# A change to a kernel

A Trainium2 kernel in Tile for eight cores. Each change is traced through the code before it is run; then its result is given, and at the end why.

## The inputs

From the reference program:

~~~python
D_MODEL = 2048
BATCH = 1
SEQ = 512
DEPTH = 1
GRID_W = 64
HEAD_DIM = 128
MIX_WIDTH = D_MODEL
NA_WIDTH = MIX_WIDTH // 2
DA_WIDTH = MIX_WIDTH - NA_WIDTH
NA_HEADS = NA_WIDTH // HEAD_DIM
DA_HEADS = DA_WIDTH // HEAD_DIM
DA_QK_DIM = HEAD_DIM // 2
NA_WIN_ROWS_MAX = 8
NA_WIN_COLS = 16
T5_BUCKETS = 32
T5_MAX_DIST = 128
D_FF = -(-8 * D_MODEL // (3 * 256)) * 256
Q_BLOCK = 128
EPS = 1e-6
PROJ_WIDTH = 3 * NA_WIDTH + 2 * DA_HEADS * 2 * DA_QK_DIM + DA_WIDTH
kernel_name = "hybrid_na_diffattn_adaln_block"
_drawn_inputs = setup_float32
def setup_float32(seed: int = 0) -> dict:
    key = jax.random.key(0)
    ks = jax.random.split(key, 20)
    f32 = jnp.float32
    D = D_MODEL
    nrm = lambda k, shape, s: jax.random.normal(k, shape, f32) * s
    return {
        "x": nrm(ks[0], (BATCH, SEQ, D), 1.0),
        "c": nrm(ks[1], (BATCH, D), 1.0),
        "w_ada": nrm(ks[2], (DEPTH, D, 6 * D), 0.5 * D ** -0.5),
        "b_ada": nrm(ks[3], (DEPTH, 6 * D), 0.01),
        "norm1_g": 1.0 + nrm(ks[4], (DEPTH, D), 0.02),
        "w_in": nrm(ks[5], (DEPTH, D, PROJ_WIDTH), D ** -0.5),
        "na_rpb": nrm(ks[6], (DEPTH, NA_HEADS, 2 * NA_WIN_ROWS_MAX - 1, 2 * NA_WIN_COLS - 1), 0.5),
        "na_out_g": 1.0 + nrm(ks[7], (DEPTH, NA_WIDTH), 0.02),
        "da_lambda": nrm(ks[8], (DEPTH, 4, DA_QK_DIM), 0.1),
        "da_subln_g": 1.0 + nrm(ks[9], (DEPTH, HEAD_DIM), 0.02),
        "t5_table": nrm(ks[10], (T5_BUCKETS, DA_HEADS), 0.5),
        "w_out": nrm(ks[11], (DEPTH, MIX_WIDTH, D), MIX_WIDTH ** -0.5),
        "norm2_g": 1.0 + nrm(ks[12], (DEPTH, D), 0.02),
        "w_gate": nrm(ks[13], (DEPTH, D, D_FF), D ** -0.5),
        "w_up": nrm(ks[14], (DEPTH, D, D_FF), D ** -0.5),
        "w_down": nrm(ks[15], (DEPTH, D_FF, D), D_FF ** -0.5),
        "final_g": 1.0 + nrm(ks[16], (D,), 0.02),
    }
def setup_float32(seed=0):
    import zlib
    import numpy as np
    out = dict(_drawn_inputs(seed))
    spreads = {}
    factors = {'b_ada': 3.978,
     'norm1_g': 8.0,
     'na_out_g': 8.0,
     'da_lambda': 5.745,
     'da_subln_g': 8.0,
     't5_table': 2.825,
     'norm2_g': 8.0,
     'final_g': 2.906}
    for name, (base, spread) in spreads.items():
        noise = np.random.default_rng([zlib.crc32(name.encode()), seed]).standard_normal(out[name].shape)
        drawn = base * np.exp(spread * noise) if base else spread * noise
        out[name] = __import__('jax').numpy.asarray(drawn.astype(out[name].dtype))
    for name, factor in factors.items():
        out[name] = (out[name] * factor).astype(out[name].dtype)
    return out
def setup_inputs():
    return {k: jnp.asarray(v).astype(jnp.bfloat16) for k, v in setup_float32(0).items()}
~~~

## The kernel

This version passes the check below. Parts that the changes do not touch are left out, as marked.

~~~python
import concourse.bass as bass
from concourse import mybir
BF = mybir.dt.bfloat16
HF = mybir.dt.float16
F32 = mybir.dt.float32
AF = mybir.ActivationFunctionType
OP = mybir.AluOpType
AX = mybir.AxisListType
EPS = 1e-6
NEG = -1.0e30
ALL = ("core_a", "core_b", "hbm")
T5_STARTS = [(-511, 15), (-90, 14), (-63, 13), (-45, 12), (-31, 11), (-22, 10), (-15, 9), (-11, 8),
             (-7, 7), (-6, 6), (-5, 5), (-4, 4), (-3, 3), (-2, 2), (-1, 1), (0, 0), (1, 17), (2, 18),
             (3, 19), (4, 20), (5, 21), (6, 22), (7, 23), (8, 24), (12, 25), (16, 26), (23, 27),
             (32, 28), (46, 29), (64, 30), (91, 31), (512, -1)]
def input_shard_spec():
    return {
        "na_rpb": (None, ALL, None, None),
        "na_out_g": (None, ALL),
        "t5_table": (None, ALL),
        "w_out": (None, None, ALL),
        "norm2_g": (None, ALL),
        "w_gate": (None, None, ALL),
        "w_up": (None, None, ALL),
        "w_down": (None, None, ALL),
        "final_g": (ALL,),
    }
def kernel(tc, ins, outs):
    nc = tc.nc
    V, S, G, T, Y = nc.vector, nc.scalar, nc.gpsimd, nc.tensor, nc.sync
# ... lines 31 to 34 left out
    def dep(a, b, sync=True):
        if not sync:
            return
        tc.add_manual_dep(a.ins, b.ins.name, mybir.DependencyInfo(
            mybir.DependencyClass.Sync if sync else mybir.DependencyClass.NoSync,
            mybir.DependencyReason.DATA), reason="order")
    queue = []
    def load(dst, src, depth=4, after=None):
        i = Y.dma_start(out=dst, in_=src)
        if len(queue) >= depth:
            dep(i, queue[-depth])
        if after is not None:
            dep(i, after)
        queue.append(i)
        return i
    PEo = tc.manual_schedule()
    with (tc.sbuf_pool(name="sb", bufs=1) as sb,
          tc.psum_pool(name="ps", bufs=1) as ps,
          tc.tile_pool(name="dr", bufs=1, space=bass.MemoryType.DRAM) as dr,
          PEo):
        NB = {"pj": 3, "sc": 2, "tr": 2, "mi": 1}
        def bank(shape, dt, name, tag="mi"):
            return ps.tile(shape, dt, name=name, tag=tag, bufs=NB[tag])
        MA = sb.tile([128, 8, 2], F32, name="MA")
        MB = sb.tile([128, 8, 2], F32, name="MB")
        M2 = sb.tile([128, 8, 4], F32, name="M2")
        ODA = sb.tile([128, 8, 512], BF, name="ODA", tag="r6", bufs=2)
        ONA = sb.tile([128, 8, 512], BF, name="ONA", tag="r6", bufs=2)
        SNA = sb.tile([128, 512], BF, name="SNA")
        X2R = sb.tile([128, 2, 8, 2, 256], BF, name="X2R", tag="r7", bufs=1)
        S2R = sb.tile([128, 2, 256], BF, name="S2R")
        arena = sb.tile([128, 12736], BF, name="arena", tag="r5", bufs=1)
        apos = [0]
        def at(n, dt=HF):
            o = apos[0]
            apos[0] += n
            assert apos[0] <= 12736
            return arena[:, o:o + n].bitcast(dt)
        with tc.collective(replica_groups=cores, sems=14, stream="one",
                           shared_outs=[MA[:], MB[:], M2[:], ODA[:], ONA[:], SNA[:], X2R[:], S2R[:]]) as c1:
            S.preload_act_table_set("natural_log_exp_and_others")
            epsc = sb.tile([128, 1], F32, name="epsc")
            V.memset(epsc[:], EPS)
            def rsqrt(dst, src, scale=1.0, bias=None, tmp=None):
                tmp = dst if tmp is None else tmp
                S.activation(tmp, src, AF.Ln, scale=scale, bias=epsc[:] if bias is None else bias)
                S.activation(dst, tmp, AF.Exp, scale=-0.5)
            def gather(cc, k, dst, src, pat="R p f -> S p R f"):
                inc = cc.remote_dma_broadcast_einops(dst, src, remote_sem=cc.sems[k], repeat=pat)
                cc.wait_inc(cc.sems[k], inc, acquire=[dst])
            cg = sb.tile([32, 128], BF, name="cg")
            S.dma_start(out=cg[0:16, :], in_=ins["c"][0].rearrange("(k p) -> k p", p=128))
            S.dma_start(out=cg[16:32, :], in_=ins["norm1_g"][0].rearrange("(k p) -> k p", p=128))
            trow = sb.tile([1, 32], BF, name="trow")
            S.dma_start(out=trow[:], in_=ins["t5_table"][:, :].rearrange("a b -> b a"))
            grow = sb.tile([4, 128], BF, name="grow")
            rp = sb.tile([15, 31], BF, name="rp")
# ... lines 92 to 94 left out
            brow = sb.tile([2, 256], BF, name="brow")
            brow2 = sb.tile([4, 256], BF, name="brow2")
            ad1 = [sb.tile([128, 16, 256], BF, name=f"ad1{s}", tag="r4", bufs=2) for s in range(2)]
            winv = ins["w_in"][0].rearrange("(k p) f -> p k f", p=128)
            SEG = [3072, 4096, 5120, 0, 1024, 2048]
            wi = sb.tile([128, 16, 6, 128], BF, name="wi", tag="r1", bufs=1)
            def load_wi(k0, k1, segs, after=None):
                for s in segs:
                    load(wi[:, k0:k1, s, :], winv[:, k0:k1, bass.ds(pid * 128 + SEG[s], 128)],
                         after=after if s == segs[0] else None)
            def load_ad1(s, h, after=None):
                load(ad1[s][:, 8 * h:8 * h + 8], wav[:, 8 * h:8 * h + 8, bass.ds(poff + 1024 * s, 256)], after=after)
            mps = {}
            xa = sb.tile([128, 4, 2048], BF, name="xa", tag="r2", bufs=2)
            xn = sb.tile([128, 4, 2048], HF, name="xn", tag="r2", bufs=2)
# ... lines 110 to 119 left out
            onesb = sb.tile([128, 128], BF, name="onesb")
            V.memset(onesb[:], 1.0)
            ident = sb.tile([128, 128], BF, name="ident")
            G.affine_select(out=ident[:], in_=onesb[:], pattern=[[-1, 128]], compare_op=OP.is_equal, fill=0.0,
                            base=0, channel_multiplier=1)
            id16 = sb.tile([128, 128], HF, name="id16")
# ... lines 126 to 128 left out
            flip = sb.tile([128, 128], BF, name="flip")
            G.affine_select(out=flip[:], in_=onesb[:], pattern=[[1, 128]], compare_op=OP.is_equal, fill=0.0,
                            base=-127, channel_multiplier=1)
            onef = sb.tile([128, 1], F32, name="onef")
            V.memset(onef[:], 1.0)
            rows_ = {}
            PB = sb.tile([15, 48], BF, name="PB")
            V.memset(PB[:], NEG)
            def rowsum(k, dst, sq_, n, nm, perm=None):
                pr = bank([128, n], F32, "pr" + nm, "tr")
                for j in range(len(sq_)):
                    T.matmul(pr[:], lhsT=onesb[:], rhs=sq_[j], start=(j == 0), stop=(j == len(sq_) - 1))
                row = sb.tile([1, n], BF, name="row" + nm, tag="row", bufs=1)
                if perm is None:
                    rows_[nm] = S.copy(out=row[:], in_=pr[0:1])
                else:
                    o_, i_ = row[:].rearrange("p (r h c) -> p r h c", r=8, h=8), pr[0:1].rearrange("p (h r c) -> p r h c", r=8, h=8)
                    V.tensor_copy(out=o_[:, 0:4], in_=i_[:, 0:4])
                    S.copy(out=o_[:, 4:8], in_=i_[:, 4:8])
                gather(c1, k, dst, row[:], "R p f -> S (R p) f")
            def spread(nm, rows, n):
                pb_ = bank([128, n], F32, "pb" + nm, "tr")
                T.matmul(pb_[:], lhsT=onesb[:], rhs=rows, start=True, stop=True)
                return pb_
            def gemv(dst, w, c0, k0=0, k1=16):
                for k in range(k0, k1):
                    T.matmul(dst, lhsT=w[:, k, c0:c0 + 128], rhs=cs[:, k:k + 1], start=(k == 0), stop=(k == 15))
            Fd = dr.tile([1, 1024], BF, name="Fd")
            Pd = dr.tile([15, 48], BF, name="Pd")
            EB = dr.tile([16, 15, 32], BF, name="EB")
            EA = dr.tile([2, 8, 15, 16], BF, name="EA")
# ... lines 160 to 162 left out
            BX = at(384, BF)
            BB, BA = BX[:, 0:256], BX[:, 256:384]
# ... lines 165 to 181 left out
            a1 = sb.tile([128, 16], F32, name="a1")
            def mod1(s):
                M = (MA, MB)[s]
                pm = bank([128, 2], F32, f"pm{s}")
                for h in range(2):
                    gemv(pm[:, h:h + 1], ad1[s], 128 * h)
                mp = sb.tile([128, 2], F32, name=f"mp{s}")
                mps[s] = V.tensor_tensor(out=mp[:], in0=pm[:], in1=bc1[:, :, s], op=OP.add)
                gather(c1, s, M[:], mp[:])
            def modulate(s):
                M = (MA, MB)[s]
                if s == 1:
                    mod_gain(s)
                for k in range(8):
                    kt = 8 * s + k
                    sh = M[:, k // 2, (k % 2):(k % 2) + 1]
                    if k % 4 == 3:
                        S.activation(xT[:, kt], xT[:, kt], AF.Identity, scale=a1[:, kt:kt + 1], bias=sh)
                    else:
                        V.tensor_scalar(out=xT[:, kt], in0=xT[:, kt], scalar1=a1[:, kt:kt + 1], scalar2=sh,
                                        op0=OP.mult, op1=OP.add)
            def mod_gain(s):
                M = (MA, MB)[s]
                V.scalar_tensor_tensor(out=a1[:, 8 * s:8 * s + 8], in0=M[:, 4:8, :].rearrange("p a b -> p (a b)"), scalar=1.0,
                                       in1=gn1[:, 8 * s:8 * s + 8], op0=OP.add, op1=OP.mult)
            xT = sb.tile([128, 16, 512], HF, name="xT", tag="r3", bufs=1)
            ms = sb.tile([128, 4, 2], F32, name="ms")
            rx = sb.tile([128, 4], F32, name="rx")
            CA = 1152
            def x_stat(t):
                S.activation(xn[:, t, 0:CA], xa[:, t, 0:CA], AF.Square, scale=2048.0 ** -0.5, accum_out=ms[:, t, 0:1])
                V.tensor_tensor_reduce(out=xn[:, t, CA:2048], in0=xa[:, t, CA:2048], in1=xa[:, t, CA:2048],
                                       scale=1.0 / 2048, scalar=EPS, op0=OP.mult, op1=OP.add, accum_out=ms[:, t, 1:2])
            def x_rs(t):
                rsqrt(rx[:, t:t + 1], ms[:, t, 0:1], bias=ms[:, t, 1:2])
            def x_tr(t):
                x_sc(t)
                x_tp(t)
            def x_sc(t):
                V.tensor_scalar(out=xn[:, t], in0=xa[:, t], scalar1=rx[:, t:t + 1], scalar2=None, op0=OP.mult)
            def x_tp(t, hs=(0, 1)):
                for h in hs:
                    pt = bank([128, 8, 128], HF, f"pt{t}{h}", (("tr", "sc"), ("tr", "sc"), ("pj", "pj"), ("pj", "sc"))[t][h])
                    for k in range(8):
                        T.transpose(pt[:, k], xn[:, t, (8 * h + k) * 128:(8 * h + k + 1) * 128], id16[:])
                    xp.append(pt)
            def x_ev(t):
                V.tensor_copy(out=xT[:, 0:8, 128 * t:128 * t + 128], in_=xp[2 * t][:])
                S.copy(out=xT[:, 8:16, 128 * t:128 * t + 128], in_=xp[2 * t + 1][:])
            xp = []
            def warm(n, nm):
                pw = bank([128, 512], F32, "pw" + nm)
                for _ in range(n):
                    T.matmul(pw[:], lhsT=ident[:], rhs=xa[:, 0, 0:512], start=True, stop=True)
            x_stat(0)
            warm(3, "0")
            pc = bank([128, 32], BF, "pc")
            T.transpose(pc[:], cg[:], ident[0:32, 0:32])
            x_rs(0)
            x_tr(0)
            x_stat(1)
            ec = sb.tile([128, 16], F32, name="ec")
            S.activation(ec[:], pc[:, 0:16], AF.Exp, scale=-1.0)
            V.tensor_scalar(out=ec[:], in0=ec[:], scalar1=1.0, scalar2=None, op0=OP.add)
            V.reciprocal(out=ec[:], in_=ec[:])
            cs = sb.tile([128, 16], HF, name="cs")
            V.tensor_tensor(out=cs[:], in0=pc[:, 0:16], in1=ec[:], op=OP.mult)
            gn1 = sb.tile([128, 16], F32, name="gn1")
            V.tensor_copy(out=gn1[:], in_=pc[:, 16:32])
            Fr = sb.tile([1, 1024], BF, name="Fr", tag="row", bufs=1)
            for (s0, b), (s1, _) in zip(T5_STARTS[:-1], T5_STARTS[1:]):
                G.tensor_copy(out=Fr[:, s0 + 511:s1 + 511], in_=trow[:, b:b + 1].to_broadcast([1, s1 - s0]))
            G.memset(Fr[:, 1023:1024], 0.0)
            x_rs(1)
# ... lines 256 to 261 left out
            for h in range(2):
                T.matmul(pb1[:, h], lhsT=brow[:, 128 * h:128 * h + 128], rhs=ident[0:2, 0:2], start=True, stop=True)
            x_sc(2)
            warm(1, "2")
            x_tp(2, (0,))
            bc1 = sb.tile([128, 2, 2], F32, name="bc1")
# ... lines 268 to 278 left out
            lamt = sb.tile([128, 4, 64], BF, name="lamt")
            Y.dma_start(out=lamt[:].rearrange("p a b -> p (a b)"),
                        in_=ins["da_lambda"][:, :, :].rearrange("o a b -> o (a b)").to_broadcast([128, 256]))
            Y.dma_start(out=grow[0:2], in_=ins["norm2_g"][0].rearrange("(k p) -> k p", p=128))
            Y.dma_start(out=grow[2:3], in_=ins["na_out_g"][:, :])
# ... lines 284 to 289 left out
            xo = sb.tile([128, 4, 256], BF, name="xo", tag="xo")
            ad2 = [sb.tile([128, 16, 512], BF, name="ad2a", tag="ffa"), sb.tile([128, 16, 256], BF, name="ad2b", tag="ffb")]
            def load_ad2(t, j, s):
                for h in range(2):
                    load(t[:, 8 * h:8 * h + 8, 256 * j:256 * j + 256], wav[:, 8 * h:8 * h + 8, bass.ds(pid * 256 + 2048 * s, 256)])
# ... lines 295 to 301 left out
            tables(0)
            G.tensor_copy(out=xo[:], in_=xa[:, :, bass.ds(pidg * 256, 256)])
            x_ev(3)
            mod_gain(0)
# ... lines 306 to 308 left out
            def dk(k0, k1):
                for k in range(k0, k1):
                    T.matmul(pqd[:], lhsT=wi[:, k, 0], rhs=hT[:, k], start=(k == 0), stop=(k == 15))
                    T.matmul(pkd[:], lhsT=wi[:, k, 1], rhs=hT[:, k], start=(k == 0), stop=(k == 15))
                    for t in range(4):
                        T.matmul(pvd[:, t], lhsT=hT[:, k, 128 * t:128 * t + 128], rhs=wi[:, k, 2], start=(k == 0 and t == 0),
                                 stop=(k == 15), skip_group_check=True)
            modulate(0)
            dk(0, 4)
# ... lines 318 to 322 left out
            wo = sb.tile([128, 16, 256], BF, name="wo", tag="r4", bufs=2)
# ... lines 324 to 326 left out
            gu = [sb.tile([128, 5, 1408], BF, name=f"gu{q}", tag="r2", bufs=2) for q in range(2)]
            gu.append(sb.tile([128, 6, 1408], BF, name="gu2", tag="r1", bufs=1))
            wgv = ins["w_gate"][0].rearrange("(k p) f -> p k f", p=128)
            wuv = ins["w_up"][0].rearrange("(k p) f -> p k f", p=128)
            def load_gu(q, k0, n, depth):
                k = 5 * q + k0
                load(gu[q][:, k0:k0 + n, 0:704], wgv[:, k:k + n], depth, rows_.get("x0", rows_.get("xo0")))
                load(gu[q][:, k0:k0 + n, 704:1408], wuv[:, k:k + n], depth)
# ... lines 335 to 338 left out
            lm = sb.tile([128, 2, 64], F32, name="lm", tag="f1", bufs=3)
            lr = sb.tile([128, 2], F32, name="lr")
            V.tensor_tensor(out=lm[:], in0=lamt[:, 0:4:2], in1=lamt[:, 1:4:2], op=OP.mult)
            V.tensor_reduce(out=lr[:], in_=lm[:], axis=AX.X, op=OP.add)
            le = sb.tile([128, 2], F32, name="le")
            S.activation(le[:], lr[:], AF.Exp)
            nlam = sb.tile([128, 1], F32, name="nlam")
# ... lines 346 to 348 left out
            G.memset(qd[0:64, 1], 0.0)
            def unflip(t, c0, c1, e):
                pf = bank([128, c1 - c0], F32, f"pf{c0}", "tr")
                T.matmul(pf[:], lhsT=flip[:], rhs=t[:, c0:c1], start=True, stop=True)
                if e is V:
                    V.tensor_copy(out=t[:, c0:c1], in_=pf[:])
                else:
                    S.copy(out=t[:, c0:c1], in_=pf[:])
            dk(8, 12)
            unflip(W5, 0, 448, V)
# ... lines 359 to 366 left out
            pg = bank([128, 12], F32, "pg")
            T.matmul(pg[:, 0:4], lhsT=grow[:], rhs=ident[0:4, 0:4], start=True, stop=True)
            for h in range(2):
                T.matmul(pg[:, 4 + 4 * h:8 + 4 * h], lhsT=brow2[:, 128 * h:128 * h + 128], rhs=ident[0:4, 0:4], start=True, stop=True)
            gcol = sb.tile([128, 4], F32, name="gcol")
            bc2 = sb.tile([128, 2, 4], F32, name="bc2")
            g08 = sb.tile([128, 1], F32, name="g08")
            def gcols():
                V.tensor_copy(out=gcol[:], in_=pg[:, 0:4])
                V.tensor_copy(out=bc2[:], in_=pg[:, 4:12].rearrange("p (h s) -> p h s", h=2))
                V.tensor_scalar(out=g08[:], in0=gcol[:, 3:4], scalar1=0.8, scalar2=None, op0=OP.mult)
            aT = at(2048).rearrange("p (a b) -> p a b", a=4)
            pbuf = [[at(512) for _ in range(2)] for _ in range(2)]
            dg = [at(256).rearrange("p (a b) -> p a b", a=2) for _ in range(2)]
            od = sb.tile([128, 512], BF, name="od")
            nmx = sb.tile([128, 4, 2], F32, name="nmx")
            sm = sb.tile([128, 4, 2], F32, name="sm")
            def bias_max(s_, b, m):
                V.tensor_tensor_reduce(out=s_, in0=s_, in1=b, scale=-1.0, scalar=3.0e38, op0=OP.add, op1=OP.min, accum_out=m)
            def da_scores(qt):
                for m in range(2):
                    s_ = bank([128, 512], F32, f"sd{qt}{m}", "sc")
                    T.matmul(s_[:], lhsT=qd[:, m, 128 * qt:128 * qt + 128], rhs=kd, start=True, stop=True)
                    bias_max(s_[:], W5[:, 384 - 128 * qt:896 - 128 * qt], nmx[:, qt, m:m + 1])
                    S.activation(pbuf[m][qt % 2], s_[:], AF.Exp, scale=-1.0, bias=nmx[:, qt, m:m + 1], accum_out=sm[:, qt, m:m + 1])
            def da_diag(qt):
                d = dg[qt % 2]
                V.reciprocal(out=sm[:, qt], in_=sm[:, qt])
                V.tensor_scalar(out=d[:, 0], in0=id16[:], scalar1=sm[:, qt, 0:1], scalar2=None, op0=OP.mult)
                V.tensor_scalar(out=d[:, 1], in0=id16[:], scalar1=nlam[:], scalar2=sm[:, qt, 1:2], op0=OP.mult, op1=OP.mult)
            def da_mix(qt):
                d = dg[qt % 2]
                pt = bank([128, 4, 128], F32, f"ptd{qt}", "tr")
                first = None
                for k in range(4):
                    for m in range(2):
                        a = T.matmul(pt[:, k], lhsT=pbuf[m][qt % 2][:, 128 * k:128 * k + 128], rhs=d[:, m],
                                     start=(k == 0 and m == 0), stop=(m == 1), skip_group_check=True)
                        if first is None:
                            first = a
                        elif m == 0:
                            dep(a, first, False)
                S.copy(out=aT[:, :, 128 * qt:128 * qt + 128], in_=pt[:])
            obuf = [at(128) for _ in range(2)]
            ssd = sb.tile([128, 4], F32, name="ssd")
# ... lines 412 to 414 left out
            def da_out(qt):
                po = mi[:, 128 * (qt % 3):128 * (qt % 3) + 128]
                for k in range(4):
                    T.matmul(po, lhsT=aT[:, k, 128 * qt:128 * qt + 128], rhs=vd[:, k], start=(k == 0), stop=(k == 3),
                             skip_group_check=True)
                pos[qt] = po
            def da_sq(qt):
                S.activation(obuf[qt % 2], pos[qt], AF.Square, scale=128.0 ** -0.5, accum_out=ssd[:, qt:qt + 1])
                rsqrt(ssd[:, qt:qt + 1], ssd[:, qt:qt + 1])
            def da_fin(qt):
                ob = obuf[qt % 2]
                V.tensor_scalar(out=ob, in0=pos[qt], scalar1=ssd[:, qt:qt + 1], scalar2=None, op0=OP.mult)
            def da_tr(qt):
                ob = obuf[qt % 2]
                pt = bank([128, 128], HF, f"pto{qt}", "tr")
                T.transpose(pt[:], ob, id16[:])
                ots[qt] = pt
            def da_ev(qt):
                pt = ots[qt]
                V.tensor_scalar(out=od[:, 128 * qt:128 * qt + 128], in0=pt[:], scalar1=g08[:, 0:1], scalar2=None, op0=OP.mult)
            g1c = sb.tile([128, 2], F32, name="g1c")
            m2p = sb.tile([128, 4], F32, name="m2p")
            xTo = sb.tile([128, 2, 512], BF, name="xTo")
            mq = [(n, z) for n in (4, 5, 0, 1, 2, 3) for z in range(2)]
            def mod2(cnt):
                for _ in range(cnt):
                    n, z = mq.pop(0)
                    i, h = n // 2, n % 2
                    a, j = ((0, 0), (0, 1), (1, 0))[i]
                    gemv(pm2[:, n:n + 1], ad2[a], 256 * j + 128 * h, 8 * z, 8 * z + 8)
            def mod2_done():
                V.scalar_tensor_tensor(out=m2p[:, 0:2], in0=pm2[:, 2:4], scalar=1.0, in1=bc2[:, :, 2], op0=OP.add, op1=OP.add)
                V.tensor_tensor(out=m2p[:, 0:2], in0=m2p[:, 0:2], in1=gcol[:, 0:2], op=OP.mult)
                V.tensor_tensor(out=m2p[:, 2:4], in0=pm2[:, 4:6], in1=bc2[:, :, 1], op=OP.add)
            pqn, pkn = bank([128, 512], F32, "pqn", "pj"), bank([128, 512], F32, "pkn", "pj")
            pvn = bank([128, 512], F32, "pvn", "pj")
            kn_ = [0]
            def nk(n, which="qkv"):
                for k in range(kn_[0], kn_[0] + n):
                    for p, s, c in ((pqn, 3, "q"), (pkn, 4, "k"), (pvn, 5, "v")):
                        if c in which:
                            T.matmul(p[:], lhsT=wi[:, k, s], rhs=hT[:, k], start=(k == 0), stop=(k == 15))
                if "v" in which:
                    kn_[0] += n
# ... lines 459 to 463 left out
            def na_scores(j):
                s_ = sns[j]
                if j == 0:
                    T.matmul(s_[0:64, 0:128], lhsT=qn[:, 0:64], rhs=kn[:, 0:128], start=True, stop=True)
                    T.matmul(s_[64:128, 0:128], lhsT=qn[:, 448:512], rhs=kn[:, 384:512], start=True, stop=True)
                else:
                    T.matmul(s_[:], lhsT=qn[:, 128 * j - 64:128 * j + 64], rhs=kn[:, 128 * j - 128:128 * j + 128],
                             start=True, stop=True, skip_group_check=True)
            da_scores(0)
            gcols()
            nk(4)
            for qt in range(4):
# ... lines 476 to 488 left out
                if qt == 2:
                    gather(c1, 3, ODA[:, :, 0:256], od[:, 0:256])
                if qt < 3:
                    da_scores(qt + 1)
# ... lines 493 to 505 left out
            nmn = sb.tile([128, 4], F32, name="nmn")
            smn = sb.tile([128, 4], F32, name="smn")
            wd = [sb.tile([128, 11, 256], BF, name=f"wd{q}", tag=("r4" if q < 2 else "r6"), bufs=2) for q in range(4)]
            wdv = ins["w_down"][0]
            def load_wd(q):
                for R in (2 * q, 2 * q + 1):
                    z = R % 2
                    load(wd[q][:, 5 * z:5 * z + 5], wdv[704 * R:704 * R + 640].rearrange("(i p) f -> p i f", p=128))
                    load(wd[q][64 * z:64 * z + 64, 10], wdv[704 * R + 640:704 * R + 704])
            pnb = [at(256) for _ in range(4)]
            pTn = [at(256).rearrange("p (a b) -> p a b", a=2) for _ in range(4)]
            dgn = [at(128) for _ in range(4)]
            def na_max(j):
                w = 128 if j == 0 else 256
                bias_max(sns[j][:, 0:w], BA if j == 0 else BB, nmn[:, j:j + 1])
            def na_exp(j):
                w = 128 if j == 0 else 256
                s_ = sns[j]
                S.activation(pnb[j][:, 0:w], s_[:, 0:w], AF.Exp, scale=-1.0, bias=nmn[:, j:j + 1], accum_out=smn[:, j:j + 1])
            def na_diag(j):
                V.reciprocal(out=smn[:, j:j + 2], in_=smn[:, j:j + 2])
                for z in (j, j + 1):
                    V.tensor_scalar(out=dgn[z], in0=id16[:], scalar1=smn[:, z:z + 1], scalar2=None, op0=OP.mult)
            def na_mix(j):
                w = 128 if j == 0 else 256
                pt = bank([128, 2, 128], F32, f"ptn{j}", ("tr", "sc", "sc", "tr")[j])
                for b in range(w // 128):
                    T.matmul(pt[:, b], lhsT=pnb[j][:, 128 * b:128 * b + 128], rhs=dgn[j], start=True, stop=True)
                if j % 2 == 0:
                    V.tensor_copy(out=pTn[j][:, 0:w // 128], in_=pt[:, 0:w // 128])
                else:
                    S.copy(out=pTn[j][:, 0:w // 128], in_=pt[:, 0:w // 128])
            sqn = sb.tile([128, 512], BF, name="sqn", tag="sq", bufs=2)
            def na_out(j):
                pT = pTn[j]
                if j == 0:
                    T.matmul(pon[:, 0:64], lhsT=vn[:, 0], rhs=pT[:, 0, 0:64], start=True, stop=True)
                    T.matmul(pon[:, 448:512], lhsT=vn[:, 3], rhs=pT[:, 0, 64:128], start=True, stop=True)
                else:
                    for b in range(2):
                        T.matmul(pon[:, 128 * j - 64:128 * j + 64], lhsT=vn[:, j - 1 + b], rhs=pT[:, b],
                                 start=(b == 0), stop=(b == 1))
            xos = {}
            def xown_pe(j):
                pt = bank([128, 4, 128], BF, f"pxo{j}", "sc")
                for t in range(4):
                    T.transpose(pt[:, t], xo[:, t, 128 * j:128 * j + 128], ident[:])
                xos[j] = pt
            def xown_ev(j):
                pt = xos[j]
                rows_[f"xo{j}"] = V.tensor_copy(out=xTo[:, j], in_=pt[:].rearrange("p a b -> p (a b)"))
            base = sb.tile([128, 2, 512], F32, name="base", tag="k4")
            pmd = {}
            def da_bmm(th, j, n=8):
                if (th, j) not in pmd:
                    pmd[th, j] = [bank([128, 256], F32, f"pmd{th}{j}", "pj"), 0]
                pd, r0 = pmd[th, j]
                for R in range(r0, r0 + n):
                    T.matmul(pd[:], lhsT=wo[:, 8 + R, 128 * j:128 * j + 128], rhs=ODA[:, R, 256 * th:256 * th + 256],
                             start=(R == 0), stop=(R == 7))
                pmd[th, j][1] += n
            def da_bev(th, j):
                V.scalar_tensor_tensor(out=base[:, j, 256 * th:256 * th + 256], in0=pmd[th, j][0][:], scalar=g1c[:, j:j + 1],
                                       in1=xTo[:, j, 256 * th:256 * th + 256], op0=OP.mult, op1=OP.add)
            na_max(0)
            na_max(1)
# ... lines 572 to 581 left out
            da_bmm(0, 0, 2)
            pvt = bank([128, 4, 128], HF, "pvt", "tr")
            for b in range(4):
                T.transpose(pvt[:, b], vnT[:, 128 * b:128 * b + 128], id16[:])
# ... lines 586 to 595 left out
            onp = sb.tile([128, 512], BF, name="onp")
            pn_nat = pon[:].rearrange("p (h r c) -> p r h c", h=8, r=8)
            on_nat = onp[:].rearrange("p (r h c) -> p r h c", r=8, h=8)
            V.tensor_scalar(out=on_nat[:, 0:4], in0=pn_nat[:, 0:4], scalar1=gcol[:, 2:3], scalar2=None, op0=OP.mult)
            gather(c1, 5, ONA[:, :, 0:256], onp[:, 0:256])
            da_fin(3)
            S.activation(sqn[:], pon[:], AF.Square)
            S.activation(on_nat[:, 4:8], pn_nat[:, 4:8], AF.Copy, scale=gcol[:, 2:3])
            da_bmm(0, 1)
            pto = bank([128, 2, 128], HF, "pto23", "tr")
            for h in range(2):
                T.transpose(pto[:, h], obuf[h], id16[:])
            V.tensor_scalar(out=od[:, 256:512], in0=pto[:].rearrange("p a b -> p (a b)"), scalar1=g08[:, 0:1], scalar2=None,
                            op0=OP.mult)
            rowsum(7, SNA[0:8], [sqn[:]], 512, "n", True)
            gather(c1, 4, ODA[:, :, 256:512], od[:, 256:512])
            gather(c1, 6, ONA[:, :, 256:512], onp[:, 256:512])
            mod2(6)
            V.tensor_tensor(out=g1c[:], in0=pm2[:, 0:2], in1=bc2[:, :, 0], op=OP.add)
            xown_pe(0)
            xown_ev(0)
# ... lines 617 to 620 left out
            x2p = sb.tile([128, 2, 2, 256], BF, name="x2p")
            sqx = [sb.tile([128, 2, 256], BF, name=f"sqx{th}", tag="sq", bufs=2) for th in range(2)]
            x2ps, xg = {}, {}
            def na_proj(th, j, r0=0, r1=8):
                if r0 == 0:
                    x2ps[th, j] = bank([128, 256], F32, f"pmn{th}{j}", "pj")
                pd = x2ps[th, j]
                for R in range(r0, r1):
                    T.matmul(pd[:], lhsT=wo[:, R, 128 * j:128 * j + 128], rhs=ONA[:, R, 256 * th:256 * th + 256],
                             start=(R == 0), stop=(R == 7))
            def x2_mul(th, j):
                t_ = sb.tile([128, 256], F32, name=f"tm{th}{j}", tag="f1", bufs=3)
                V.scalar_tensor_tensor(out=t_[:], in0=x2ps[th, j][:], scalar=g1c[:, j:j + 1],
                                       in1=rn[:, 256 * th:256 * th + 256], op0=OP.mult, op1=OP.mult)
                xg[th, j] = t_
            def x2_add(th, j):
                V.tensor_tensor(out=x2p[:, th, j], in0=xg[th, j][:], in1=base[:, j, 256 * th:256 * th + 256], op=OP.add)
            def x2_sq(th, j):
                S.activation(sqx[th][:, j], x2p[:, th, j], AF.Square)
            def x2_send(th, j):
                gather(c1, 8 + 2 * th + j, X2R[:, th, :, j], x2p[:, th, j])
            def x2_sums(th):
                rowsum(12 + th, S2R[0:8, th], [sqx[th][:, 0], sqx[th][:, 1]], 256, f"x{th}")
            na_proj(0, 0, 0, 4)
            rn = sb.tile([128, 512], F32, name="rn")
            pbn = spread("n", SNA[:], 512)
            for th in range(2):
                z = slice(256 * th, 256 * th + 256)
                rsqrt(rn[:, z], pbn[:, z], scale=1.0 / 1024)
            na_proj(0, 0, 4, 8)
            x2_mul(0, 0)
            x2_add(0, 0)
            x2_send(0, 0)
            x2_sq(0, 0)
            na_proj(0, 1)
            x2_mul(0, 1)
            x2_add(0, 1)
            x2_sq(0, 1)
            mod2(4)
            mod2_done()
            gather(c1, 2, M2[:], m2p[:])
            da_bmm(1, 0, 6)
            x2_sums(0)
            da_bmm(1, 0, 2)
            da_bev(1, 0)
            x2_send(0, 1)
            da_bmm(1, 1)
            da_bev(1, 1)
            na_proj(1, 0)
            x2_mul(1, 0)
            x2_add(1, 0)
            load_gu(0, 4, 1, 4)
            load_gu(0, 3, 1, 4)
            load_gu(1, 0, 2, 4)
            load_gu(1, 2, 3, 4)
            load_gu(2, 0, 2, 3)
            load_gu(2, 2, 2, 3)
            load_gu(2, 4, 2, 3)
            r2s = [sb.tile([128, 256], HF, name=f"r2b{th}") for th in range(2)]
            def norm2(th):
                pb_ = spread(f"x{th}", S2R[:, th], 256)
                t_ = sb.tile([128, 256], F32, name=f"ln{th}", tag="f1", bufs=3)
                rsqrt(r2s[th][:], pb_[:], scale=1.0 / 2048, tmp=t_[:])
            h2 = sb.tile([128, 16, 512], BF, name="h2", tag="r3", bufs=1)
            KO = [0, 2, 1, 4, 3, 6, 5, 8, 7, 9, 10, 12, 11, 13, 14, 15]
            hts = {}
            def h2_tt(th, k):
                t_ = sb.tile([128, 256], BF, name=f"ht{th}{k}", tag="ht", bufs=3)
                V.tensor_tensor(out=t_[:], in0=X2R[:, th, k // 2, k % 2], in1=r2s[th][:], op=OP.mult)
                hts[k] = t_
            def h2_mod(th, k):
                o_ = h2[:, k, 256 * th:256 * th + 256]
                sc_, bi_ = M2[:, k // 2, k % 2:k % 2 + 1], M2[:, k // 2, 2 + k % 2:3 + k % 2]
                if (k // 2) % 2 == 1:
                    S.activation(o_, hts[k][:], AF.Identity, scale=sc_, bias=bi_)
                else:
                    V.tensor_scalar(out=o_, in0=hts[k][:], scalar1=sc_, scalar2=bi_, op0=OP.mult, op1=OP.add)
            def make_h2(th, i0=0, i1=16):
                for k in KO[i0:i1]:
                    h2_tt(th, k)
                    h2_mod(th, k)
            norm2(0)
            na_proj(1, 1)
            h2_tt(0, 0)
            h2_tt(0, 2)
            h2_mod(0, 0)
            h2_mod(0, 2)
            x2_mul(1, 1)
            for k in (1, 4):
                h2_tt(0, k)
                h2_mod(0, k)
            x2_add(1, 1)
            for k in KO[4:8]:
                h2_tt(0, k)
                h2_mod(0, k)
            g2b = sb.tile([128, 256], F32, name="g2b")
            sdum = sb.tile([128, 1], F32, name="sdum")
            x2t = sb.tile([128, 4, 256], BF, name="x2t", tag="xo")
            def x2_tok(t):
                pt = bank([128, 2, 128], BF, f"px{t}", "tr")
                for j in range(2):
                    T.transpose(pt[:, j], x2p[:, t // 2, j, 128 * (t % 2):128 * (t % 2) + 128], ident[:])
                V.tensor_copy(out=x2t[:, t], in_=pt[:].rearrange("p a b -> p (a b)"))
            make_h2(0, 8, 16)
            gu5 = sb.tile([128, 16, 128], BF, name="gu5", tag="k4")
            def gu5_copy(q):
                n = gu[q].shape[1]
                for z in range(2):
                    rows_["gu5"] = G.tensor_copy(out=gu5[:, 5 * q:5 * q + n, 64 * z:64 * z + 64], in_=gu[q][:, :, 640 + 704 * z:704 + 704 * z])
            for j in range(2):
                x2_sq(1, j)
            def mm(pt, th, i, k):
                w = gu[min(k // 5, 2)][:, k - 5 * min(k // 5, 2)]
                r = h2[:, k, 256 * th:256 * th + 256]
                if i < 5:
                    a = T.matmul(pt[:, 0], lhsT=w[:, 128 * i:128 * i + 128], rhs=r, start=(k == KO[0]), stop=(k == KO[-1]))
                    b = T.matmul(pt[:, 1], lhsT=w[:, 704 + 128 * i:832 + 128 * i], rhs=r, start=False, stop=(k == KO[-1]),
                                 skip_group_check=True)
                    if k == KO[0]:
                        dep(b, a, False)
                else:
                    T.matmul(pt[:, 0], lhsT=gu5[:, k], rhs=r,
                             start=(k == KO[0]), stop=(k == KO[-1]))
            pts = [bank([128, 2, 256], F32, f"gu0{i}", ("pj", "pj", "pj", "sc")[i]) for i in range(4)]
            for k in KO:
                for i in range(4):
                    mm(pts[i], 0, i, k)
                if k == 12:
                    norm2(1)
                    S.activation(sdum[:], onef[:], AF.Silu)
                if k == 5:
                    gu5_copy(0)
                    x2_sums(1)
                    gu5_copy(1)
                    gu5_copy(2)
                    for j in range(2):
                        x2_send(1, j)
                    ad2c = sb.tile([128, 16, 256], BF, name="ad2c", tag="r4", bufs=2)
                    for h in range(2):
                        load(ad2c[:, 8 * h:8 * h + 8], wav[:, 8 * h:8 * h + 8, bass.ds(pid * 256 + 2048 * 5, 256)], 4, rows_["gu5"] if h == 0 else None)
                    gfb = sb.tile([128, 256], BF, name="gfb")
                    Y.dma_start(out=gfb[:], in_=ins["final_g"][:].rearrange("(o f) -> o f", o=1).to_broadcast([128, 256]))
                    load_wd(0)
                    for q in range(1, 4):
                        load_wd(q)
        FFa = [sb.tile([128, 4, 8, 256], BF, name="FFa0", tag="ffa")]
        FFb = [sb.tile([128, 17, 256], BF, name="FFb0", tag="ffb")]
        FF1 = sb.tile([128, 49, 256], BF, name="FF1", tag="r5", bufs=1)
        FFa.append(FF1[:, 0:32].rearrange("p (i r) f -> p i r f", i=4))
        FFb.append(FF1[:, 32:49])
        with tc.collective(replica_groups=cores, sems=12, stream="one", shared_outs=[FFa[0][:], FFb[0][:], FF1[:]]) as c2:
            def finish_ff(cc, k, pt, th, i):
                n = 128 if i < 5 else 64
                s_ = sb.tile([128, 256], BF, name=f"sl{th}{i}", tag="sl", bufs=2)
                S.activation(s_[0:n], pt[0:n, 0], AF.Silu)
                f_ = sb.tile([128, 256], BF, name=f"fp{th}{i}", tag="fp", bufs=4)
                if i < 5:
                    V.tensor_tensor(out=f_[:], in0=s_[:], in1=pt[:, 1], op=OP.mult)
                    gather(cc, k, FFa[th][:, i] if i < 4 else FFb[th][:, 0:8], f_[:])
                else:
                    u_ = sb.tile([64, 256], F32, name=f"u{th}", tag="f1", bufs=3)
                    V.tensor_copy(out=u_[:], in_=pt[64:128, 0])
                    V.tensor_tensor(out=f_[0:64], in0=s_[0:64], in1=u_[:], op=OP.mult)
                    d0, d1 = FFb[th][0:64, 9:17], FFb[th][64:128, 8:16]
                    inc = cc.remote_dma_broadcast_einops(d0, f_[0:64], remote_sem=cc.sems[k], repeat="R p f -> S p R f")
                    inc += cc.remote_dma_broadcast_einops(d1, f_[0:64], remote_sem=cc.sems[k], repeat="R p f -> S p R f")
                    cc.wait_inc(cc.sems[k], inc, acquire=[d0, d1])
            def gu_mm(th, i, hook=None):
                pt = bank([128, 2, 256], F32, f"gu{th}{i}", "pj" if (th, i) in ((0, 5), (1, 0), (1, 1), (1, 3), (1, 5)) else "sc")
                for n, k in enumerate(KO):
                    if n == 8 and hook is not None:
                        hook()
                    mm(pt, th, i, k)
                return pt
            def rest(th, i):
                finish_ff(c2, 6 * th + i, gu_mm(th, i), th, i)
            def second():
                for i in range(4):
                    make_h2(1, 4 * i, 4 * i + 4)
                    finish_ff(c2, i, pts[i], 0, i)
            second()
            rest(0, 4)
            rest(0, 5)
            pgc = bank([128, 2], F32, "pgc", "tr")
            for h in range(2):
                gemv(pgc[:, h:h + 1], ad2c, 128 * h)
            g2c = sb.tile([128, 2], F32, name="g2c")
            V.tensor_tensor(out=g2c[:], in0=pgc[:], in1=bc2[:, :, 3], op=OP.add)
            g2d = sb.tile([128, 2, 128], HF, name="g2d")
            for h in range(2):
                V.tensor_scalar(out=g2d[:, h], in0=id16[:], scalar1=g2c[:, h:h + 1], scalar2=None, op0=OP.mult)
            rest(1, 0)
            pg2 = bank([128, 256], F32, "pg2", "tr")
            T.matmul(pg2[:], lhsT=onesb[:], rhs=g2d[:].rearrange("p a b -> p (a b)"), start=True, stop=True)
            V.tensor_copy(out=g2b[:], in_=pg2[:])
            for i in range(1, 6):
                rest(1, i)
                if i in (1, 2):
                    x2_tok(2 * i - 2)
                    x2_tok(2 * i - 1)
        FINS = sb.tile([128, 4136], F32, name="FIN", tag="r7", bufs=1)
        FIN = FINS[:, 0:3096].rearrange("p (t r f) -> p t r f", t=3, r=8)
        FIN3 = [FINS[:, 3096 + 520 * h:3616 + 520 * h].rearrange("p (r f) -> p r f", r=8) for h in range(2)]
        ot = sb.tile([128, 4, 2048], BF, name="ot", tag="r3", bufs=1)
        S.preload_act_table_set("natural_log_exp_and_others")
        with tc.collective(replica_groups=cores, sems=5, stream="one", shared_outs=[FINS[:]]) as c3:
            def down(pd, t, c0, c1):
                th, o = t // 2, 128 * (t % 2)
                n = 0
                for i in range(5):
                    for R in range(8):
                        a = FFa[th][:, i, R, o:o + 128] if i < 4 else FFb[th][:, R, o:o + 128]
                        T.matmul(pd, lhsT=a, rhs=wd[R // 2][:, 5 * (R % 2) + i, c0:c1], start=(n == 0), stop=False)
                        n += 1
                for q in range(4):
                    T.matmul(pd, lhsT=FFb[th][:, 9 + 2 * q, o:o + 128], rhs=wd[q][:, 10, c0:c1], start=False, stop=(q == 3))
            def x3_send(pd, t, c0, c1, dst, k):
                n = c1 - c0
                nm = f"{t}{c0}"
                t_ = sb.tile([128, n], F32, name="t1" + nm, tag="f1", bufs=3)
                V.tensor_tensor(out=t_[:], in0=pd, in1=g2b[:, c0:c1], op=OP.mult)
                x3 = sb.tile([128, n], F32, name="x3" + nm, tag="f1", bufs=3)
                V.tensor_tensor(out=x3[:], in0=t_[:], in1=x2t[:, t, c0:c1], op=OP.add)
                fp = sb.tile([128, n // 2 + 1], F32, name="fin" + nm, tag="fin", bufs=2)
                S.activation(t_[:], x3[:], AF.Square, accum_out=fp[:, n // 2:n // 2 + 1])
                i = V.tensor_tensor(out=fp[:, 0:n // 2].bitcast(BF), in0=x3[:], in1=gfb[:, c0:c1], op=OP.mult)
                gather(c3, k, dst, fp[:], "R p f -> S p R f")
                return i
            def row_scale(t, sums):
                ss = sb.tile([128, 2], F32, name=f"ss{t}")
                for h, v in enumerate(sums):
                    V.tensor_reduce(out=ss[:, h:h + 1], in_=v, axis=AX.XY, op=OP.add)
                rf = sb.tile([128, 1], F32, name=f"rf{t}")
                if len(sums) == 2:
                    V.tensor_tensor(out=ss[:, 0:1], in0=ss[:, 0:1], in1=ss[:, 1:2], op=OP.add)
                rsqrt(rf[:], ss[:, 0:1], scale=1.0 / 2048)
                return rf
            def full(t):
                pd = bank([128, 256], F32, f"pdn{t}", "pj")
                down(pd[:], t, 0, 256)
                return x3_send(pd[:], t, 0, 256, FIN[:, t], t)
            def half(h):
                pd = bank([128, 128], F32, f"pdn3{h}", "pj")
                down(pd[:], 3, 128 * h, 128 * h + 128)
                return x3_send(pd[:], 3, 128 * h, 128 * h + 128, FIN3[h], 3 + h)
            def norm(t):
                rf = row_scale(t, [FIN[:, t, :, 128:129]])
                V.tensor_scalar(out=ot[:, t].rearrange("p (r f) -> p r f", f=256),
                                in0=FIN[:, t, :, 0:128].bitcast(BF), scalar1=rf[:, 0:1], scalar2=None, op0=OP.mult)
            def store(t):
                return Y.dma_start(out=out[128 * t:128 * t + 128, :], in_=ot[:, t])
            full(0)
            full(1)
            norm(0)
            store(0)
            full(2)
            norm(1)
            store(1)
            half(0)
# ... lines 880 to 883 left out
            for r0, r1 in ((0, 2), (2, 5), (5, 8)):
                for h in range(2):
                    V.tensor_scalar(out=ot[:, 3, 256 * r0:256 * r1].rearrange("p (r f) -> p r f", f=256)[:, :, 128 * h:128 * h + 128],
                                    in0=FIN3[h][:, r0:r1, 0:64].bitcast(BF), scalar1=rf[:, 0:1], scalar2=None, op0=OP.mult)
                Y.dma_start(out=out[384:512, 256 * r0:256 * r1], in_=ot[:, 3, 256 * r0:256 * r1])
~~~

## The check

Each version is built for the chip and then run in the instruction-level simulator with its race detector on. The run must end, and the outputs must be finite and agree with the reference within bounds. A version can fail by a data race, a semaphore race, a deadlock, NaN or inf, wrong values, a read of memory that it has not written, or a refusal by the build. The simulator fills memory that was never written with NaN and refuses most reads of bytes that still belong to an earlier tile. Tile gives a tile its slot at its first write; tiles of one tag take their slots in the order in which the code first writes them, while other ready work may be reordered; a deadlock over slots is found when the kernel is built.

## Change 1, to the kernel above

~~~diff
--- before.py
+++ after.py
@@ -655,7 +655,7 @@
             na_proj(0, 1)
             x2_mul(0, 1)
             x2_add(0, 1)
-            x2_sq(0, 1)
+            V.tensor_tensor(out=sqx[0][:, 1], in0=x2p[:, 0, 1], in1=x2p[:, 0, 1], op=OP.mult)
             mod2(4)
             mod2_done()
             gather(c1, 2, M2[:], m2p[:])
@@ -666,9 +666,7 @@
             x2_send(0, 1)
             da_bmm(1, 1)
             da_bev(1, 1)
-            na_proj(1, 0)
-            x2_mul(1, 0)
-            x2_add(1, 0)
+            na_proj(1, 0, 0, 4)
             load_gu(0, 4, 1, 4)
             load_gu(0, 3, 1, 4)
             load_gu(1, 0, 2, 4)
@@ -700,6 +698,9 @@
                     h2_tt(th, k)
                     h2_mod(th, k)
             norm2(0)
+            na_proj(1, 0, 4, 8)
+            x2_mul(1, 0)
+            x2_add(1, 0)
             na_proj(1, 1)
             h2_tt(0, 0)
             h2_tt(0, 2)
@@ -713,15 +714,8 @@
             for k in KO[4:8]:
                 h2_tt(0, k)
                 h2_mod(0, k)
-            g2b = sb.tile([128, 256], F32, name="g2b")
+            g2b = sb.tile([128, 256], BF, name="g2b")
             sdum = sb.tile([128, 1], F32, name="sdum")
-            x2t = sb.tile([128, 4, 256], BF, name="x2t", tag="xo")
-            def x2_tok(t):
-                pt = bank([128, 2, 128], BF, f"px{t}", "tr")
-                for j in range(2):
-                    T.transpose(pt[:, j], x2p[:, t // 2, j, 128 * (t % 2):128 * (t % 2) + 128], ident[:])
-                V.tensor_copy(out=x2t[:, t], in_=pt[:].rearrange("p a b -> p (a b)"))
-            make_h2(0, 8, 16)
             gu5 = sb.tile([128, 16, 128], BF, name="gu5", tag="k4")
             def gu5_copy(q):
                 n = gu[q].shape[1]
@@ -815,9 +809,9 @@
             V.tensor_copy(out=g2b[:], in_=pg2[:])
             for i in range(1, 6):
                 rest(1, i)
-                if i in (1, 2):
-                    x2_tok(2 * i - 2)
-                    x2_tok(2 * i - 1)
+                if i < 5:
+                    V.tensor_tensor(out=wd[i - 1][:], in0=wd[i - 1][:],
+                                    in1=g2b[:].rearrange("p (o f) -> p o f", o=1).to_broadcast([128, 11, 256]), op=OP.mult)
         FINS = sb.tile([128, 4136], F32, name="FIN", tag="r7", bufs=1)
         FIN = FINS[:, 0:3096].rearrange("p (t r f) -> p t r f", t=3, r=8)
         FIN3 = [FINS[:, 3096 + 520 * h:3616 + 520 * h].rearrange("p (r f) -> p r f", r=8) for h in range(2)]
@@ -832,18 +826,18 @@
                         a = FFa[th][:, i, R, o:o + 128] if i < 4 else FFb[th][:, R, o:o + 128]
                         T.matmul(pd, lhsT=a, rhs=wd[R // 2][:, 5 * (R % 2) + i, c0:c1], start=(n == 0), stop=False)
                         n += 1
+                for j in range(c0 // 128, c1 // 128):
+                    T.matmul(pd[:, 128 * j - c0:128 * j + 128 - c0], lhsT=x2p[:, th, j, o:o + 128], rhs=ident[:],
+                             start=False, stop=False, skip_group_check=True)
                 for q in range(4):
                     T.matmul(pd, lhsT=FFb[th][:, 9 + 2 * q, o:o + 128], rhs=wd[q][:, 10, c0:c1], start=False, stop=(q == 3))
             def x3_send(pd, t, c0, c1, dst, k):
                 n = c1 - c0
                 nm = f"{t}{c0}"
                 t_ = sb.tile([128, n], F32, name="t1" + nm, tag="f1", bufs=3)
-                V.tensor_tensor(out=t_[:], in0=pd, in1=g2b[:, c0:c1], op=OP.mult)
-                x3 = sb.tile([128, n], F32, name="x3" + nm, tag="f1", bufs=3)
-                V.tensor_tensor(out=x3[:], in0=t_[:], in1=x2t[:, t, c0:c1], op=OP.add)
                 fp = sb.tile([128, n // 2 + 1], F32, name="fin" + nm, tag="fin", bufs=2)
-                S.activation(t_[:], x3[:], AF.Square, accum_out=fp[:, n // 2:n // 2 + 1])
-                i = V.tensor_tensor(out=fp[:, 0:n // 2].bitcast(BF), in0=x3[:], in1=gfb[:, c0:c1], op=OP.mult)
+                i = V.tensor_tensor(out=fp[:, 0:n // 2].bitcast(BF), in0=pd, in1=gfb[:, c0:c1], op=OP.mult)
+                S.activation(t_[:], pd, AF.Square, accum_out=fp[:, n // 2:n // 2 + 1])
                 gather(c3, k, dst, fp[:], "R p f -> S p R f")
                 return i
             def row_scale(t, sums):
~~~

### Trace

1. Hunks in order.
 - Hunk 1: `x2_sq(0, 1)` on the scalar engine becomes a vector multiply into `sqx[0][:, 1]`.
 - Hunk 2: `na_proj(1, 0)` is cut to R 0..3; `x2_mul(1, 0)` and `x2_add(1, 0)` leave this place.
 - Hunk 3: R 4..7, `x2_mul(1, 0)` and `x2_add(1, 0)` go after `norm2(0)`. This touches tag "pj" (3 banks) and "f1" (3 slots).
 - Hunk 4: `g2b` becomes BF; the `x2t` tile and `x2_tok` go, and with them the line `make_h2(0, 8, 16)`.
 - Hunk 5: the `x2_tok` calls go; `wd[0..3]` are multiplied in place by `g2b` after `rest(1, 1..4)`.
 - Hunk 6: `down` adds identity matmuls of `x2p`; `x3_send` reads `pd` directly on V and on S.

2. Hunk 1. Does the second half of `sqx[0]` still have a writer before `x2_sums(0)`? The new line writes `sqx[0][:, 1]`, [128, 256] BF, from `x2p[:, 0, 1]`, which `x2_add(0, 1)` wrote on the line before. Both inputs are SBUF tensors at partition 0, so no quadrant mismatch arises. `x2_sums(0)` then reads `sqx[0][:, 0]` (from `x2_sq(0, 0)`) and `sqx[0][:, 1]`. Every byte has a writer.

3. Hunks 2 and 3, PSUM. `pmn10` takes a "pj" bank at R=0 with `start=(R == 0)`. R 0..3 run, then `norm2(0)` issues a matmul into `pbx0`, tag "tr", a different bank. R 4..7 then continue with start False, and R=7 stops. The Trainium skill's page on PSUM says `first_mm` clears only the bank that holds its output, so the intervening spread leaves the partial sum of `pmn10` alone. `r0 != 0` skips a new allocation, and `x2ps[1, 0]` is the same tile.

4. Hunks 2 and 3, slots. "pj" in order: `pmd10`, `pmd11`, `pmn10`, `pmn11`, then the three `gu0` tiles. `pmd10` and `pmd11` are read by `da_bev(1, 0)` and `da_bev(1, 1)`, both before the split, so `pmn11` finds a freed bank. "f1" order is now `tm00`, `tm01`, `ln0`, `tm10`, `tm11`; `tm00` and `tm01` are consumed by their `x2_add`, and `ln0` by the Exp in `rsqrt`. Could the PE stall for ever at `spread("x0")`? It needs `S2R`, sent by `x2_sums(0)`, which does not need `pmn10`. No cycle shows.

5. Hunk 3, readers of the moved values. `x2p[:, 1, 0]` is read by `x2_sq(1, 0)` and `x2_send(1, 0)`, both later than the new place of `x2_add(1, 0)`. `base`, tag "k4", is last read by `x2_add(1, 1)`, ahead of the first write of `gu5` in the same slot. That order holds.

6. Hunk 4, `g2b` as BF. Its writer is `V.tensor_copy(out=g2b[:], in_=pg2[:])`, PSUM to SBUF with a cast; the PSUM page's restriction on narrow writes is for writes into PSUM. Its readers are now the `wd` multiplies. Legal.

7. Hunk 4, removed `x2t`. Its readers were `x2_tok` and `x3_send`. Both calls to `x2_tok` and the `x2t` operand of `x3_send` are removed by hunks 5 and 6. No dangling name remains.

8. Hunk 4, removed `make_h2(0, 8, 16)`. Who now writes `h2[:, k, 0:256]` for the second half of KO? KO is [0, 2, 1, 4, 3, 6, 5, 8, 7, 9, 10, 12, 11, 13, 14, 15]. Writers of th=0 that remain: `h2_mod(0, 0)`, `h2_mod(0, 2)`, the loop `for k in (1, 4)`, and `for k in KO[4:8]`, which is 3, 6, 5, 8. So k = 0, 2, 1, 4, 3, 6, 5, 8 are written. For 7, 9, 10, 12, 11, 13, 14, 15 no `h2_mod(0, k)` is left.

9. Could some other printed line fill them? `second()` calls `make_h2(1, 4 * i, 4 * i + 4)`, i = 0..3, whose output is `h2[:, k, 256:512]`: the other token half. The code from `h2`'s creation to the end of the gate loop is printed in full, and the only later omission, four lines near the stores, comes after `h2` has been read. No writer exists.

10. The reader: `for k in KO: for i in range(4): mm(pts[i], 0, i, k)` with `r = h2[:, k, 256 * th:256 * th + 256]`, th=0. First trip k=0: written. Trip 8, k=8: written, the last of KO[4:8]. Trip 9, k=7: `h2[:, 7, 0:256]`, bytes 7168 to 7680 of each partition of the tile, has no write. Trips 10 to 16 are the same, last k=15. `rest(0, 4)` and `rest(0, 5)` read them again.

11. What lies in those bytes? `h2` is [128, 16, 512] BF with tag "r3", bufs=1; `xT` is [128, 16, 512] HF with the same tag, 16384 bytes each. `h2` takes the slot of `xT` at the write of `h2_mod(0, 0)`. The region of k=7, columns 0:256, was last written as `xT[:, 7, 0:256]`, so it still belongs to the earlier tile. The simulator refuses such a read on every schedule, as no instruction anywhere could be ordered before it.

12. Hunk 5. Is `wd` fully written before the in-place multiply? `load_wd(q)` fills rows 0..4 (z=0), 5..9 (z=1), and row 10 in partitions 0:64 and 64:128. All 11 rows of 128 partitions are covered. `g2b` is copied from `pg2` before the loop. The broadcast operand has step 0 on the 11 rows and [128, 11, 256] shape. `wd[3]` is scaled after `rest(1, 4)`, before `down`. Scaling columns f by the gate before the sum matches the removed multiplication of `pd`.

13. Hunk 6, `down`. For `full`, c0=0, c1=256: j=0, 1 write `pd[:, 0:128]` and `pd[:, 128:256]`. For `half(1)`, c0=128: j=1 writes `pd[:, 0:128]`. The first matmul over all columns set the bits, so start False adds. `x2p[:, th, j, o:o + 128]` is [128 features, 128 tokens], and times identity gives tokens by features: the residual. `x2p` and `ident` are both BF.

14. Hunk 6, `x3_send`. V reads `pd` (its one PSUM input) with `gfb` in SBUF; S then reads `pd`. The Trainium skill warns that two engines reading one bank collide; Tile serialises any same-bank pair of two engines within a tensor, so the pair is ordered. The outputs to `fp` are disjoint: words 0..n/2-1, and word n/2.

15. Weighing. Hunks 1, 2, 3, 5 and 6 close, and no build refusal is seen. The removal of `make_h2(0, 8, 16)` along with the `x2_tok` block leaves eight of sixteen k rows of the first token half without a writer, and the gate and up matmuls read them at trip 9. This is certain on every schedule and is met before any wrong number reaches an output. The forecast is a refused read of bytes that still belong to `xT`.

Verdict before the run: it reads memory that it has not written, or goes out of bounds (chance of passing: 2 in 100).

### Result

The version read memory that it had not written, or went out of bounds.

~~~text
concourse.bass_interp.WorkerFailure: Worker process crashed during simulation: 1 (exit code 1), 2 (exit code 1), 3 (exit code 1), 4 (exit code 1), 5 (exit code 1), 6 (exit code 1), 7 (exit code 1), 8 (exit code 1)
Worker 1 raised RuntimeError: Attempt to read data for sbuf tensor h2_1109 (id: 85) accessed memory that's potentially conflicting with
- xT_171 (line 207, id: 34)
(The other workers' errors are in this exception's `raised`, and on stderr.)
~~~

## Trying a fix

Steps 8 to 11 found this fault: the refused tensor `h2_1109` (id 85) is `h2`, and `xT_171` (line 207, id 34) is the earlier tile of tag "r3". A repair must restore `make_h2(0, 8, 16)` before the `mm` loop; its old place keeps the engine order.

~~~diff
--- before.py
+++ after.py
@@ -717,4 +717,5 @@
             g2b = sb.tile([128, 256], BF, name="g2b")
             sdum = sb.tile([128, 1], F32, name="sdum")
+            make_h2(0, 8, 16)
             gu5 = sb.tile([128, 16, 128], BF, name="gu5", tag="k4")
             def gu5_copy(q):
~~~

With the line back, KO[8:16] = 7, 9, 10, 12, 11, 13, 14, 15 join the eight rows already written, so all sixteen rows of the first token half have a writer before `mm` reads them. The line needs only `X2R`, `r2s[0]` and `M2`, all ready by then, and the "ht" slots rotate as before. What stays untested is later: `wd` scaled in BF adds rounding, and the identity matmuls of `x2p` enter an open group. Both look sound. Chance of passing: 89 in 100.

The patched version passed the check.

The pass confirms that the restored line cures the refused read; the patched version was not run on a chip. It gives up nothing that the change set out to do and adds no needless order. The cause's "must restore `make_h2(0, 8, 16)` before the `mm` loop" is too strong: each row need only be written before its own `mm`. Hunks 5 and 6 passed only together with the rest, so neither is proven alone.

## Why change 1 failed

The rule, from the check above: the simulator refuses most reads of bytes that still belong to an earlier tile. Taking over a slot at the first write does not fill the pieces that nothing writes. Before the change, `make_h2(0, 8, 16)`, the line after the body of `x2_tok`, wrote them ahead of the gate loop. By the code, a chip would multiply stale `xT` data into the gate and up products and give wrong values (not run).

The trace in hindsight. The forecast was right. Steps 8 to 11 decided it. Step 7 is false in calling `x2_tok` a reader of `x2t`: `x2_tok` wrote it (`V.tensor_copy(out=x2t[:, t], ...)`), and the one printed reader was `x3_send`; that no name dangles still holds. The "pj" and "f1" lists of step 4 hold as the parts of those orders around the moved lines. The first result does not test hunks 5 and 6; the patched version keeps them, so their reads and the scaled `wd` passed the same check.

To carry over. When a block of helper code is deleted, read its last lines for a call that does other work, and for every tile it wrote count the indices still written against the indices that a later loop reads.
